# A change to a kernel

A Trainium2 kernel in Tile. Each change is traced through the code before it is run; then its result is given, and at the end why.

## The inputs

From the reference program:

~~~python
D_MODEL = 1024
BATCH = 1
SEQ = 1024
DEPTH = 2
GRID_W = 64
CTX_LEN = 256
EPS = 1e-6
HEAD_DIM = 64
ROPE_BASE = 10000.0
HG_HEADS = 4
HG_DK = 64
HG_DV = 64
HG_QK = HG_HEADS * HG_DK
HG_WIDTH = HG_HEADS * HG_DV
HG_CHUNK = 16
ATT_HEADS = 8
ATT_KV_HEADS = 2
ATT_GROUP = ATT_HEADS // ATT_KV_HEADS
ATT_WIDTH = ATT_HEADS * HEAD_DIM
ATT_KV_WIDTH = ATT_KV_HEADS * HEAD_DIM
WINDOW = 128
ATT_BLOCK = 128
LRU_WIDTH = 256
LRU_BLOCKS = 4
LRU_BLOCK = LRU_WIDTH // LRU_BLOCKS
LRU_C = 8.0
LRU_CONV = 4
LRU_CONV_LEFT = 2
D_FF = 2816
FFN_CONV = 3
MIX_WIDTH = HG_WIDTH + ATT_WIDTH + LRU_WIDTH
IN_SPLITS = (HG_QK, HG_QK, HG_QK, HG_WIDTH, HG_WIDTH, ATT_WIDTH, ATT_KV_WIDTH, ATT_KV_WIDTH, LRU_WIDTH, LRU_WIDTH)
IN_WIDTH = sum(IN_SPLITS)
kernel_name = 'hybrid_hgrn2_swa_rglru_dit_block'
_drawn_inputs = setup_inputs
def setup_inputs(seed: int = 0) -> dict:
    key = jax.random.key(seed)
    ks = jax.random.split(key, 26)
    f32 = jnp.float32
    def nrm(k, shape, scale):
        return jax.random.normal(k, shape, f32) * scale
    d = D_MODEL
    u = jax.random.uniform(ks[18], (DEPTH, 2, LRU_WIDTH), f32, 0.9, 0.999)
    a_base = u ** (1.0 / LRU_C)
    return {
        'x': nrm(ks[0], (BATCH, SEQ, d), 1.0),
        'c': nrm(ks[1], (BATCH, d), 1.0),
        'ctx': nrm(ks[2], (BATCH, CTX_LEN, d), 1.0),
        'c_ctx': nrm(ks[3], (d,), 1.0),
        'ada_w': nrm(ks[4], (DEPTH, d, 6 * d), 0.5 * d ** -0.5),
        'ada_b': nrm(ks[5], (DEPTH, 6 * d), 0.01),
        'norm_mix_g': 1.0 + nrm(ks[6], (DEPTH, d), 0.1),
        'norm_ffn_g': 1.0 + nrm(ks[7], (DEPTH, d), 0.1),
        'w_in': nrm(ks[8], (DEPTH, d, IN_WIDTH), d ** -0.5),
        'hg_lb_raw': 1.0 + nrm(ks[9], (DEPTH, HG_QK), 0.5),
        'hg_norm_g': 1.0 + nrm(ks[10], (DEPTH, HG_WIDTH), 0.1),
        'att_sink': nrm(ks[11], (DEPTH, ATT_HEADS), 0.5),
        'lru_conv_w': nrm(ks[12], (DEPTH, LRU_CONV, LRU_WIDTH), LRU_CONV ** -0.5),
        'lru_conv_b': nrm(ks[13], (DEPTH, LRU_WIDTH), 0.01),
        'lru_w_r': nrm(ks[14], (DEPTH, 2, LRU_BLOCKS, LRU_BLOCK, LRU_BLOCK), LRU_BLOCK ** -0.5),
        'lru_b_r': nrm(ks[15], (DEPTH, 2, LRU_WIDTH), 0.01),
        'lru_w_i': nrm(ks[16], (DEPTH, 2, LRU_BLOCKS, LRU_BLOCK, LRU_BLOCK), LRU_BLOCK ** -0.5),
        'lru_b_i': nrm(ks[17], (DEPTH, 2, LRU_WIDTH), 0.01),
        'lru_lambda': jnp.log(a_base) - jnp.log1p(-a_base),
        'w_out': nrm(ks[19], (DEPTH, MIX_WIDTH, d), MIX_WIDTH ** -0.5),
        'ffn_w_up': nrm(ks[20], (DEPTH, d, 2 * D_FF), d ** -0.5),
        'ffn_conv_w': nrm(ks[21], (DEPTH, FFN_CONV, 2 * D_FF), FFN_CONV ** -0.5),
        'ffn_conv_b': nrm(ks[22], (DEPTH, 2 * D_FF), 0.01),
        'ffn_w_down': nrm(ks[23], (DEPTH, D_FF, d), D_FF ** -0.5),
        'final_norm_g': 1.0 + nrm(ks[24], (d,), 0.1),
    }
def setup_inputs(seed=0):
    import zlib
    import numpy as np
    out = dict(_drawn_inputs(seed))
    spreads = {}
    factors = {'hg_lb_raw': 8.0,
     'hg_norm_g': 4.181,
     'att_sink': 22.424,
     'lru_conv_b': 3.281,
     'lru_b_r': 64.0,
     'lru_b_i': 39.556,
     'ffn_conv_b': 8.0}
    for name, (base, spread) in spreads.items():
        noise = np.random.default_rng([zlib.crc32(name.encode()), seed]).standard_normal(out[name].shape)
        drawn = base * np.exp(spread * noise) if base else spread * noise
        out[name] = jnp.asarray(drawn.astype(out[name].dtype))
    for name, factor in factors.items():
        out[name] = (out[name] * factor).astype(out[name].dtype)
    return out
~~~

## The kernel

This version passes the check below. Parts that the changes do not touch are left out, as marked.

~~~python
from contextlib import ExitStack
import numpy as np
import concourse.bass as bass
import concourse.tile as tile
from concourse import mybir
from concourse._compat import with_exitstack
F32 = mybir.dt.float32
F32R = mybir.dt.float32r
BF16 = mybir.dt.bfloat16
U8 = mybir.dt.uint8
AF = mybir.ActivationFunctionType
ALU = mybir.AluOpType
PSUM = bass.MemoryType.PSUM
DRAM = bass.MemoryType.DRAM
P = 128
D = 1024
KT = 8
T = 1024
C = 256
TT = T + C
DEPTH = 2
EPS = 1e-6
DFF = 2816
NF = DFF // P
INW = 2816
O_Q, O_FF, O_FB, O_I, O_G = 0, 256, 512, 768, 1024
O_AQ, O_AK, O_AV, O_LX, O_LY = 1280, 1792, 1920, 2048, 2304
N4, N2, N1 = 33, 8, 25
def _consts():
    ident = np.eye(P, dtype=np.float32)
    ones = np.full((P, P), 1.0 / D, np.float32)
    blk = np.kron(np.eye(2, dtype=np.float32), np.full((64, 64), 1.0 / 64, np.float32))
# ... lines 33 to 39 left out
    diag = np.tile(s[:, None] == t[None, :], (1, 2)).astype(np.float32)
    i = np.arange(P)
    band = np.stack([np.where(i[None, :] >= i[:, None], 0.0, 1e30),
                     np.where(i[None, :] <= i[:, None], 0.0, 1e30)], 1).astype(np.float32)
    cf = np.concatenate([ident, ones, blk, rot, diag, band.reshape(P, 256)], 1).astype(np.float32)
    lv = np.stack([((s[:, None] // m) ^ 1) == (t[None, :] // m) for m in (1, 2, 4, 8, 16, 32)], 1)
    lv = np.tile(lv, (1, 1, 2)).astype(np.float32)
    inv = (np.float32(10000.0) ** (-np.arange(16, dtype=np.float32) / np.float32(16))).astype(np.float32)
    r = np.repeat(np.arange(T // 64, dtype=np.float32), 64)
    col = np.tile(np.arange(64, dtype=np.float32), T // 64)
    ang = np.concatenate([r[:, None] * inv, col[:, None] * inv], 1).astype(np.float32)
    ang = np.tile(ang, (1, 4)).T.astype(np.float64)
    cs = np.stack([np.cos(ang), np.sin(ang)], 1).astype(np.float32)
    return {"cf": cf, "lv": lv, "cs": np.ascontiguousarray(cs)}
PE_ENGINE = mybir.EngineType.PE
ACT_ENGINE = mybir.EngineType.Activation
POOL_ENGINE = mybir.EngineType.Pool
SP_ENGINE = mybir.EngineType.SP
LN_EXP = "natural_log_exp_and_others"
class InOrder:
    def __init__(self, tc, engine):
        self.tc, self.engine, self.last = tc, engine, None
    def __enter__(self):
        self.n0 = len(self.tc.nc.cur_bb.bb.instructions)
    def __exit__(self, *a):
        dep = mybir.DependencyInfo(mybir.DependencyClass.NoSync, mybir.DependencyReason.DATA)
        for i in self.tc.nc.cur_bb.bb.instructions[self.n0:]:
            if i.engine == self.engine:
                if self.last is not None:
                    self.tc.add_manual_dep(i, self.last, dep, reason="order")
                self.last = i.name
@with_exitstack
def tile_dit(ctx: ExitStack, tc: tile.TileContext, x, c, ctxt, c_ctx, ada_w, ada_b, norm_mix_g, norm_ffn_g,
             w_in, hg_lb_raw, hg_norm_g, att_sink, lru_conv_w, lru_conv_b, lru_w_r, lru_b_r, lru_w_i,
             lru_b_i, lru_lambda, w_out, ffn_w_up, ffn_conv_w, ffn_conv_b, ffn_w_down, final_norm_g,
             cf, lv, cs, out, dbg=None):
    nc = tc.nc
    V, S, G, PE = nc.vector, nc.scalar, nc.gpsimd, nc.tensor
    mult, add, sub = ALU.mult, ALU.add, ALU.subtract
    const = ctx.enter_context(tc.tile_pool(name="const", bufs=1))
    gp = ctx.enter_context(tc.tile_pool(name="gp", bufs=1))
    pp = ctx.enter_context(tc.tile_pool(name="pp", bufs=2, space=PSUM))
    dp = ctx.enter_context(tc.tile_pool(name="dp", bufs=1, space=DRAM))
    def ps(name):
        return pp.tile([P, 1024], F32, tag="a", name=name, bufs=2)
    def pb1(name):
        return pp.tile([P, 512], F32, tag="b", name=name, bufs=4)
    def L(name, dt=F32):
        return gp.tile([P, 1024], dt, tag="h4", name=name, bufs=N4)
    def H2(name, dt=F32):
        return gp.tile([P, 512], dt, tag="h2", name=name, bufs=N2)
    def X(name, dt=F32):
        return gp.tile([P, C], dt, tag="h1", name=name, bufs=N1)
    def wtile(tag, name, dt, bufs=2):
        return gp.tile([P, 1024], dt, tag=tag, name=name, bufs=bufs)
    def tiny(name, shape, bufs):
        return gp.tile(shape, F32, tag=name, name=name, bufs=bufs)
    def tap(name, ap):
        if dbg is not None and name in dbg:
            G.dma_start(out=dbg[name], in_=ap)
    cft = const.tile([P, 896], F32, name="cft")
    nc.sync.dma_start(out=cft, in_=cf)
    ident, ones, blk, rot = (cft[:, i * P:(i + 1) * P] for i in range(4))
    diag = cft[:, 512:640]
    lvt = const.tile([P, 6, P], U8, name="lvt")
    lvf = L("lvf")[:, 0:768].rearrange("p (a b) -> p a b", a=6)
    nc.sync.dma_start(out=lvf, in_=lv)
    V.tensor_copy(out=lvt, in_=lvf)
    bft = const.tile([P, 3, P], BF16, name="bft")
    S.copy(out=bft[:, 0, :], in_=ident)
    S.copy(out=bft[:, 1:3, :], in_=cft[:, 640:896].rearrange("p (a b) -> p a b", a=2))
    identb = bft[:, 0, :]
    sink = const.tile([P, DEPTH, 8], F32, name="sink")
    nc.sync.dma_start(out=sink, in_=att_sink.partition_broadcast(P))
    nsink = const.tile([P, DEPTH, 8], F32, name="nsink")
    S.mul(out=nsink, in_=sink, mul=-1.0)
    rows = {}
    def pack(items):
        n = sum(a.shape[0] for _, a in items)
        rt = H2("rt")[:, 0:P]
        o = 0
        for _, a in items:
            nc.sync.dma_start(out=rt[o:o + a.shape[0], :], in_=a)
            o += a.shape[0]
        p_ = pb1("rps")
        PE.transpose(out=p_[:, 0:n], in_=rt[0:n, :], identity=ident[0:n, 0:n])
        ct = const.tile([P, n], F32, name="col_" + items[0][0])
        V.tensor_copy(out=ct, in_=p_[:, 0:n])
        o = 0
        for nm, a in items:
            rows[nm] = ct[:, o:o + a.shape[0]]
            o += a.shape[0]
    def rv(a, s_):
        return a.rearrange(s_, p=P)
    pack([("c", rv(c, "b (k p) -> (b k) p")), ("cc", rv(c_ctx, "(k p) -> k p")),
          ("ada_b", rv(ada_b, "l (k p) -> (l k) p")), ("nm", rv(norm_mix_g, "l (k p) -> (l k) p"))])
    cl = const.tile([P, KT, 32], F32, name="cl")
    G.memset(cl, 0.0)
    S.activation(out=cl[:, :, 0], in_=rows["c"], func=AF.Silu)
    S.activation(out=cl[:, :, 1], in_=rows["cc"], func=AF.Silu)
    mod = [const.tile([P, 48, 2], F32, name=f"mod{l}") for l in range(DEPTH)]
    def ada_gen(l, t, al, order=None):
        pt = pb1("ada")
        for k in range(KT):
            for hf in range(2):
                wr = al()
                c0 = t * 2048 + hf * 1024
                with order or ExitStack():
                    nc.sync.dma_start(out=wr, in_=ada_w[l, k * P:(k + 1) * P, c0:c0 + 1024])
                for j in range(2):
                    q = 2 * hf + j
                    PE.matmul(out=pt[32 * q:32 * q + 32, 0:512], lhsT=cl[:, k, :], rhs=wr[:, j * 512:(j + 1) * 512],
                              start=(k == 0), stop=(k == KT - 1), tile_position=(0, 32 * q))
                if not (k == KT - 1 and hf == 1):
                    yield
        ev = H2("adaev")
        S.copy(out=ev, in_=pt[:, 0:512])
        pt = pb1("adat")
        for q4 in range(4):
            PE.transpose(out=pt[:, q4 * P:(q4 + 1) * P], in_=ev[:, q4 * P:(q4 + 1) * P], identity=ident)
        src = pt.rearrange("p (q j r) -> p j q r", q=4, j=4)[:, :, :, 0:2]
        b = rows["ada_b"][:, l * 48 + t * 16:l * 48 + t * 16 + 16]
        m_ = mod[l][:, t * 16:(t + 1) * 16, :].rearrange("p (j q) s -> p j q s", j=4)
        V.tensor_tensor(out=m_, in0=src,
                        in1=b.rearrange("p (j q) -> p j q", j=4).unsqueeze(3).to_broadcast([P, 4, 4, 2]), op=add)
        yield
    acol = {}
    def ada_fin(l, which):
        g = rows["nm"] if which == 0 else rows["nf"]
        a = const.tile([P, 2, KT], F32, name=f"acol{l}{which}")
        b0 = 8 + 24 * which
        for s_ in range(2):
            V.scalar_tensor_tensor(out=a[:, s_, :], in0=mod[l][:, b0:b0 + 8, s_], scalar=1.0,
                                   in1=g[:, l * 8:l * 8 + 8], op0=add, op1=mult)
        acol[l, which] = a
    epsc = const.tile([P, 1], F32, name="epsc")
    G.memset(epsc, EPS)
    def rsqrt(o, tmp, v, order):
        with order:
            S.preload_act_table_set(LN_EXP)
            S.activation(out=o, in_=v, func=AF.Ln, bias=epsc)
            S.activation(out=o, in_=o, func=AF.Exp, scale=-0.5)
        S.activation(out=tmp, in_=o, func=AF.Square)
        V.scalar_tensor_tensor(out=tmp, in0=v, scalar=EPS, in1=tmp, op0=add, op1=mult)
        V.tensor_scalar(out=tmp, in0=tmp, scalar1=-0.5, scalar2=1.5, op0=mult, op1=add)
        V.tensor_tensor(out=o, in0=o, in1=tmp, op=mult)
    def rms(ms, n):
        s_, o, t = (ms[:, i, 0:n] for i in range(3))
        with InOrder(tc, ACT_ENGINE):
            S.preload_act_table_set(LN_EXP)
            S.activation(out=o, in_=s_, func=AF.Ln, scale=1.0 / D, bias=epsc)
            S.activation(out=o, in_=o, func=AF.Exp, scale=-0.5)
        V.tensor_scalar(out=s_, in0=s_, scalar1=1.0 / D, scalar2=EPS, op0=mult, op1=add)
        V.tensor_tensor(out=t, in0=o, in1=o, op=mult)
        V.tensor_tensor(out=t, in0=t, in1=s_, op=mult)
        V.tensor_scalar(out=t, in0=t, scalar1=-0.5, scalar2=1.5, op0=mult, op1=add)
        V.tensor_tensor(out=o, in0=o, in1=t, op=mult)
    def rstd_of(xs, n):
        pm = pb1("pm")
        order = InOrder(tc, ACT_ENGINE)
        for k2 in range(4):
            sq = L("sq").rearrange("p (i n) -> p i n", i=2)[:, :, 0:n]
            for i in range(2):
                with order:
                    S.activation(out=sq[:, i, :], in_=xs[2 * k2 + i], func=AF.Square)
            V.tensor_tensor(out=sq[:, 0, :], in0=sq[:, 0, :], in1=sq[:, 1, :], op=add)
            PE.matmul(out=pm[:, 0:n], lhsT=ones, rhs=sq[:, 0, :], start=(k2 == 0), stop=(k2 == 3))
        rs = H2("rs")[:, 0:n]
        r2 = H2("r2")[:, 0:n]
        rsqrt(rs, r2, pm[:, 0:n], order)
        return rs
    def norm_block(xs, hi, lo, sl, l, which, s_):
        w = sl.stop - sl.start
        rs = []
        def step(k):
            A_ = acol[l, which][:, s_, k:k + 1]
            B_ = mod[l][:, 24 * which + k, s_:s_ + 1]
            hm = H2("hm")[:, 0:w]
            V.scalar_tensor_tensor(out=hm, in0=xs[k][:, sl], scalar=A_, in1=rs[0], op0=mult, op1=mult)
            S.activation(out=hi[k][:, sl], in_=hm, func=AF.Identity, bias=B_)
            V.scalar_tensor_tensor(out=lo[k][:, sl], in0=hm, scalar=B_, in1=hi[k][:, sl].bitcast(F32), op0=add, op1=sub)
        return [lambda: rs.append(rstd_of([a[:, sl] for a in xs], w))] + [lambda k=k: step(k) for k in range(KT)]
    def run(steps, n=1000):
        while n > 0 and steps:
            steps.pop(0)()
            n -= 1
    B0, B1, BC = slice(0, 512), slice(512, 1024), slice(0, C)
    def new_h(mk, pre):
        return [mk(f"{pre}h{k}", F32R) for k in range(KT)], [mk(f"{pre}l{k}", F32R) for k in range(KT)]
    def split(hi, lo, raw):
        S.copy(out=hi, in_=raw)
        V.tensor_tensor(out=lo, in0=raw, in1=hi.bitcast(F32), op=sub)
    def k8(t_):
        return t_.rearrange("p (k f) -> p k f", k=KT)
    def load_w(*srcs, ring="wr"):
        raw = wtile(ring, "wr", F32, 1)
        for ks, psl, fs, a in srcs:
            nc.sync.dma_start(out=k8(raw)[psl, ks, fs], in_=a)
        hi = wtile("wh", "wh", F32R)
        lo = wtile("wl", "wl", F32R)
        split(hi, lo, raw)
        return [k8(hi)[:, k, :] for k in range(KT)], [k8(lo)[:, k, :] for k in range(KT)]
    ALL = slice(None)
    def w_cols(w2, c0, n=P):
        return w2[:, c0:c0 + n].rearrange("(k p) f -> p k f", p=P)
    def mm3(o, wh, wl, hh, hl):
        nk = len(wh)
        for k in range(nk):
            for pi in range(3):
                PE.matmul(out=o, lhsT=wl[k] if pi == 2 else wh[k], rhs=hl[k] if pi == 1 else hh[k],
                          start=(k == 0 and pi == 0), stop=(k == nk - 1 and pi == 2))
    def cut(h, sl):
        return [a[:, sl] for a in h[0]], [a[:, sl] for a in h[1]]
    xpark = [dp.tile([P, KT, T], F32, name=f"xpark{i}") for i in range(DEPTH)]
    cpark = dp.tile([P, KT, C], F32, name="cpark")
    adas = []
    def ada_step(n):
        while n > 0 and adas:
            try:
                next(adas[0])
                n -= 1
            except StopIteration:
                adas.pop(0)
    order = InOrder(tc, SP_ENGINE)
    xl = [L(f"x{k}") for k in range(KT)]
    xc = [X(f"xc{k}") for k in range(KT)]
    xn = [L(f"n{k}") for k in range(KT)]
    xnc = [X(f"nc{k}") for k in range(KT)]
    rts = []
    for r in range(TT // P):
        rts.append(L("ld"))
        with order:
            nc.sync.dma_start(out=rts[r], in_=x[0, r * P:(r + 1) * P, :] if r < T // P else ctxt[0, (r - 8) * P:(r - 7) * P, :])
    for r0, n, xs, ns in ((0, 4, xl, xn), (4, 4, xl, xn), (8, 2, xc, xnc)):
        sl = slice(0, 256) if r0 == 8 else slice(r0 * P, (r0 + n) * P)
        ms = tiny("xst", [P, 3, 4], 3)
        def transposed(dst):
            for k in range(KT):
                pt = pb1("xt")
                for r in range(n):
                    PE.transpose(out=pt[:, r * P:(r + 1) * P], in_=rts[r0 + r][:, k * P:(k + 1) * P], identity=ident)
                (S.copy if k % 2 else V.tensor_copy)(out=dst[k][:, sl], in_=pt[:, 0:n * P])
        for r in range(n):
            jk = L("jk")
            S.activation(out=jk, in_=rts[r0 + r], func=AF.Square, accum_out=ms[:, 0, r:r + 1])
        transposed(xs)
        rms(ms, n)
        for r in range(n):
            V.tensor_scalar(out=rts[r0 + r], in0=rts[r0 + r], scalar1=ms[:, 1, r:r + 1], scalar2=None, op0=mult)
        transposed(ns)
    for _ in ada_gen(0, 0, lambda: L("aw"), order):
        pass
    ada_fin(0, 0)
    aring = [["wd"], 0]
    def ada_tile():
        aring[1] += 1
        return wtile(aring[0][aring[1] % len(aring[0])], "aw", F32, 1)
    adas += [ada_gen(l_, t_, ada_tile) for l_, t_ in ((0, 1), (0, 2), (1, 0), (1, 1), (1, 2))]
    hl, hc = new_h(L, "h"), new_h(X, "c")
    for xs, h, sl, s_ in ((xn, hl, B0, 0), (xn, hl, B1, 0), (xnc, hc, BC, 1)):
        for k in range(KT):
            A_, B_, a = acol[0, 0][:, s_, k:k + 1], mod[0][:, k, s_:s_ + 1], xs[k][:, sl]
            S.activation(out=h[0][k][:, sl], in_=a, func=AF.Identity, scale=A_, bias=B_)
            V.tensor_scalar(out=a, in0=a, scalar1=A_, scalar2=B_, op0=mult, op1=add)
            V.tensor_tensor(out=h[1][k][:, sl], in0=a, in1=h[0][k][:, sl].bitcast(F32), op=sub)
    porder = InOrder(tc, POOL_ENGINE)
    with porder:
        G.tensor_copy(out=tiny("pj", [P, 1], 1), in_=acol[0, 0][:, 0, 0:1])
        for k in range(KT):
            G.dma_start(out=xpark[0][:, k, :], in_=xl[k])
            G.dma_start(out=cpark[:, k, :], in_=xc[k])
    late = order
    with late:
        pack([("nf", rv(norm_ffn_g, "l (k p) -> (l k) p")),
              ("lb", rv(hg_lb_raw, "l (k p) -> (l k) p")), ("hn", rv(hg_norm_g, "l (k p) -> (l k) p")),
              ("lcw", rv(lru_conv_w, "l t (k p) -> (l t k) p")), ("lcb", rv(lru_conv_b, "l (k p) -> (l k) p")),
              ("lbr", rv(lru_b_r, "l d (k p) -> (l d k) p")), ("lbi", rv(lru_b_i, "l d (k p) -> (l d k) p")),
              ("lam", rv(lru_lambda, "l d (k p) -> (l d k) p")),
              ("fcb0", rv(ffn_conv_b[0], "(k p) -> k p"))])
        pack([("fcb1", rv(ffn_conv_b[1], "(k p) -> k p")), ("fcw00", rv(ffn_conv_w[0, 0], "(k p) -> k p"))])
        pack([("fcw01", rv(ffn_conv_w[0, 1], "(k p) -> k p")), ("fcw02", rv(ffn_conv_w[0, 2], "(k p) -> k p"))])
        pack([("fcw10", rv(ffn_conv_w[1, 0], "(k p) -> k p")), ("fcw11", rv(ffn_conv_w[1, 1], "(k p) -> k p"))])
        pack([("fcw12", rv(ffn_conv_w[1, 2], "(k p) -> k p"))])
    lbt = const.tile([P, 6, 2], F32, name="lbt")
    r0, r1 = rows["lb"][:, 0:2], rows["lb"][:, 2:4]
    V.tensor_tensor(out=lbt[:, 0, :], in0=r0, in1=r1, op=ALU.max)
    V.tensor_tensor(out=lbt[:, 1, :], in0=r0, in1=lbt[:, 0, :], op=sub)
    V.tensor_tensor(out=lbt[:, 2, :], in0=r1, in1=lbt[:, 0, :], op=sub)
    S.activation(out=lbt[:, 1:3, :], in_=lbt[:, 1:3, :], func=AF.Exp)
    V.tensor_tensor(out=lbt[:, 3, :], in0=lbt[:, 1, :], in1=lbt[:, 2, :], op=add)
    V.reciprocal(out=lbt[:, 3, :], in_=lbt[:, 3, :])
    V.tensor_tensor(out=lbt[:, 4, :], in0=lbt[:, 2, :], in1=lbt[:, 3, :], op=mult)
    V.tensor_scalar(out=lbt[:, 5, :], in0=lbt[:, 4, :], scalar1=-1.0, scalar2=1.0, op0=mult, op1=add)
    lb, oml = lbt[:, 4, :], lbt[:, 5, :]
    lam = const.tile([P, 5, 8], F32, name="lam")
    V.tensor_scalar(out=lam[:, 0, :], in0=rows["lam"], scalar1=-1.0, scalar2=0.0, op0=mult, op1=ALU.max)
    S.activation(out=lam[:, 1, :], in_=rows["lam"], func=AF.Abs)
    S.activation(out=lam[:, 1, :], in_=lam[:, 1, :], func=AF.Exp, scale=-1.0)
    S.activation(out=lam[:, 2, :], in_=lam[:, 1, :], func=AF.Ln, bias=1.0)
    V.tensor_tensor(out=lam[:, 0, :], in0=lam[:, 0, :], in1=lam[:, 2, :], op=add)
    V.tensor_scalar(out=lam[:, 3, :], in0=lam[:, 0, :], scalar1=8.0, scalar2=None, op0=mult)
    V.tensor_scalar(out=lam[:, 4, :], in0=lam[:, 0, :], scalar1=-8.0, scalar2=None, op0=mult)
    UN = ((0, C), (C, 512), (C + 512, 512))
    KVN = ({c_: c_ + 1 for c_ in range(9)}, {1: 0, 0: 9, **{c_: c_ - 1 for c_ in range(3, 10)}})
    def hsl(hd):
        return slice(64 * hd, 64 * hd + 64)
    def vw(t_, off, dims):
        return bass.AP(t_.tensor, t_.offset + off, [list(t_.ap[0])] + [list(d) for d in dims])
    def sel(t_, m, w, q0, n):
        return vw(t_, q0, [(2 * m, n // (2 * m)), (w + m, 2), (1, m)])
    def mixers(l, hl, hc):
        want = l < DEPTH - 1
        W = w_in[l]
        def proj(srcs, lat=True, cx=True):
            wh, wl = load_w(*srcs)
            pl = pc = None
            if lat:
                pl = ps("pl")
                for b in (B0, B1):
                    mm3(pl[:, b], wh, wl, *cut(hl, b))
            if cx:
                pc = pb1("pc")[:, 0:C]
                mm3(pc, wh, wl, *cut(hc, BC))
            ada_step(2)
            return pl, pc
        def pr(c0, **kw):
            return proj([(ALL, ALL, ALL, w_cols(W, c0))], **kw)
        wiv = []
        for k0 in range(0, KT, 2):
            raw, hi, lo = (f_[:, 0:768].rearrange("p (k f) -> p k f", k=2) for f_ in (L("ivr"), L("ivh", F32R), L("ivl", F32R)))
            rows_ = W[k0 * P:(k0 + 2) * P]
            with late if l == 0 else ExitStack():
                nc.sync.dma_start(out=raw[:, :, 0:256], in_=rows_[:, O_I:O_I + 256].rearrange("(k p) f -> p k f", p=P))
                nc.sync.dma_start(out=raw[:, :, 256:384], in_=rows_[:, O_AV:O_AV + P].rearrange("(k p) f -> p k f", p=P))
            split(hi, lo, raw)
            wiv += [(hi[:, i, :], lo[:, i, :]) for i in range(2)]
        it = [H2("itc"), L("it1"), L("it2")]
        it = [a.rearrange("p (c f) -> p c f", f=256) for a in it]
        vtl, vtc = L("vt").rearrange("p (c f) -> p c f", f=P), X("vtc").rearrange("p (c f) -> p c f", f=P)
        def vt(ch):
            return vtc[:, ch, :] if ch < 2 else vtl[:, ch - 2, :]
        for ch in list(range(2, 10)) + [0, 1]:
            hh, t0 = (hc, ch * P) if ch < 2 else (hl, (ch - 2) * P)
            po = pb1("iv")
            for k in range(KT):
                for pi in range(3):
                    PE.matmul(out=po[:, 0:384], lhsT=hh[1 if pi == 1 else 0][k][:, t0:t0 + P],
                              rhs=wiv[k][1 if pi == 2 else 0], start=(k == 0 and pi == 0), stop=(k == 7 and pi == 2))
            S.copy(out=it[(ch + 2) // 4][:, ch if ch < 2 else (ch - 2) % 4, :], in_=po[:, 0:256])
            V.tensor_copy(out=vt(ch), in_=po[:, 256:384])
        def hg_in(p):
            fk = L("FKc").rearrange("p (a t) -> p a t", a=4)
            F2 = [fk[:, 0:2, :]] + [L("F2").rearrange("p (d t) -> p d t", d=2) for _ in range(2)]
            K2 = [fk[:, 2:4, :]] + [L("K2").rearrange("p (d t) -> p d t", d=2) for _ in range(2)]
            def srcs_of(pl, pc):
                return [pc, pl[:, B0], pl[:, B1]]
            for d, o_ in ((0, O_FF), (1, O_FB)):
                pl, pc = pr(o_ + p * P)
                for g, a in enumerate(srcs_of(pl, pc)):
                    S.activation(out=F2[g][:, d, :], in_=a, func=AF.Sigmoid)
                    S.activation(out=K2[g][:, d, :], in_=a, func=AF.Sigmoid, scale=-1.0)
                    if l > 0:
                        V.tensor_scalar(out=F2[g][:, d, :], in0=F2[g][:, d, :], scalar1=oml[:, p:p + 1],
                                        scalar2=lb[:, p:p + 1], op0=mult, op1=add)
            pl, pc = pr(O_Q + p * P, cx=want)
            qpl = L("qp")
            qp = [X("qpc") if want else None, qpl[:, B0], qpl[:, B1]]
            for g, a in enumerate(srcs_of(pl, pc)):
                if a is None:
                    continue
                sg = H2("sg")[:, 0:UN[g][1]]
                S.activation(out=sg, in_=a, func=AF.Sigmoid)
                if l > 0:
# ... lines 413 to 419 left out
        def hg_scan(p, F2, K2, qp):
            oSl, oSc = L("oS"), (X("oSc") if want else None)
            oS = [oSc, oSl[:, B0], oSl[:, B1]]
            STl = L("ST").rearrange("p (d c e) -> p d c e", d=2, e=64)
            STc = X("STc").rearrange("p (d c e) -> p d c e", d=2, e=64)
            def ST(d, ch):
                return STc[:, d, ch, :] if ch < 2 else STl[:, d, ch - 2, :]
            Tc, Q2 = {}, [None] * 3
            for g in (1, 2, 0):
# ... lines 429 to 431 left out
                f2, k2, q_ = F2[g], K2[g], qp[g]
                hasq = q_ is not None
                def scores(kw, view, across=0):
                    z = qz[zi[0] % 2]
                    zi[0] += 1
                    for hd in range(2):
                        o_ = z[hsl(hd), hd, 0:w]
                        if len(view.shape) == 4:
                            o_ = o_.rearrange("p (b h i) -> p b h i", h=2, i=view.shape[3])
                        S.copy(out=o_, in_=view[hsl(hd)])
                    pv = pb1("hd").rearrange("p (c f) -> p c f", f=P)[:, 0:nch]
                    for ci in range(nch):
                        for hf in range(2):
                            b = ci * P + (hf ^ across) * 64
                            PE.matmul(out=pv[64 * hf:64 * hf + 64, ci, :].rearrange("p (h t) -> p h t", h=2), lhsT=kw(ci, hf),
                                      rhs=z[:, :, b:b + 64], start=True, stop=True)
                    return pv
                if hasq:
                    q2 = (L("Q2") if g else H2("Q2"))[:, 0:2 * w].rearrange("p (d t) -> p d t", d=2)
                    Q2[g] = q2
                    V.tensor_tensor(out=q2[:, 1, :], in0=q_, in1=f2[:, 0, :], op=mult)
                    V.tensor_tensor(out=q2[:, 0, :], in0=q_, in1=f2[:, 1, :], op=mult)
                    kd = H2("kd")[:, 0:w]
                    V.tensor_tensor(out=kd, in0=k2[:, 0, :], in1=k2[:, 1, :], op=add)
                    Sx = (L("Sx") if g else H2("Sx"))[:, 0:2 * w].rearrange("p (c o f) -> p c o f", o=2, f=P)
                    pv = scores(lambda ci, hf: kd[:, ci * P + hf * 64:ci * P + hf * 64 + 64], q_)
                    V.tensor_tensor(out=Sx[:, :, 0, :], in0=pv, in1=diag.unsqueeze(1).to_broadcast([P, nch, P]), op=mult)
                Tm = f2
                m = 1
                for li in range(7):
                    nm_ = w // m
                    nb = nm_ // 2
                    if hasq and m < 64:
                        ks = H2("ks")[:, 0:w]
                        S.copy(out=ks.rearrange("p (b h i) -> p b h i", h=2, i=m), in_=sel(k2, m, w, 0, w))
                        pv = scores(lambda ci, hf: ks[:, ci * P + hf * 64:ci * P + hf * 64 + 64], sel(q2, m, w, 0, w))
                        V.copy_predicated(out=Sx[:, :, 0, :], mask=lvt[:, li, :].unsqueeze(1).to_broadcast([P, nch, P]), data=pv)
                    elif hasq:
                        pv = scores(lambda ci, hf: k2[:, hf, ci * P + hf * 64:ci * P + hf * 64 + 64],
                                    sel(q2, m, w, 0, w), 1)
                        S.copy(out=Sx[:, :, 1, :], in_=pv)
                    if hasq:
                        tq = vw(Tm, nm_ + 1, [(2, nb), (-(nm_ + 1), 2), (0, m)])
# ... lines 475 to 477 left out
                    if m < 64:
                        Tn = (H2 if nm_ > C else X)("Tn")[:, 0:nm_].rearrange("p (d t) -> p d t", d=2)
                    else:
                        Tn = tiny("tc", [P, 2, 4], 6)[:, :, 0:nch]
                    V.tensor_tensor(out=Tn, in0=Tm[:, :, 0::2], in1=Tm[:, :, 1::2], op=mult)
                    Tm = Tn
                    m *= 2
                Tc[g] = Tm
                if hasq:
                    po = [pb1("ho") for _ in range(2)]
                    for ci in range(nch):
                        for hd in range(2):
                            for hf in range(2):
                                v_ = it[g][hsl(hf), ci, (2 * p + hd) * 64:(2 * p + hd) * 64 + 64]
                                s_ = Sx[hsl(hf), ci, :, hd * 64:hd * 64 + 64]
                                o_ = po[hf][hsl(hd), ci * P:(ci + 1) * P]
                                PE.matmul(out=o_.rearrange("p (o t) -> p o t", o=2), lhsT=v_,
                                          rhs=s_ if hf == 0 else s_[:, ::-1, :], start=True, stop=True)
                    S.copy(out=oS[g], in_=po[0][:, 0:w])
                    V.tensor_tensor(out=oS[g], in0=oS[g], in1=po[1][:, 0:w], op=add)
                kt = (L if g else H2)("kt")[:, 0:2 * w].rearrange("p (d f) -> p d f", d=2)
                for d in range(2):
                    po = pb1("kt")
                    for ci in range(nch):
                        PE.transpose(out=po[:, ci * P:(ci + 1) * P], in_=k2[:, d, ci * P:(ci + 1) * P], identity=ident)
                    S.copy(out=kt[:, d, :], in_=po[:, 0:w])
                po = pb1("kv")
                pv = po[:, 0:2 * nch * 64].rearrange("p (d c e) -> p d c e", d=2, e=64)
                for d in range(2):
                    cis = [ci for ci in range(nch) if ch0 + ci in KVN[d]]
                    for ci in cis:
                        for hd in range(2):
                            PE.matmul(out=pv[hsl(hd), d, ci, :], lhsT=kt[:, d, ci * P + 64 * hd:ci * P + 64 * hd + 64],
                                      rhs=it[g][:, ci, (2 * p + hd) * 64:(2 * p + hd) * 64 + 64], start=True, stop=True)
                    if g == 0:
                        for ci in cis:
                            S.copy(out=ST(d, KVN[d][ci]), in_=pv[:, d, ci, :])
                    else:
                        a, n = cis[0], len(cis)
                        b = KVN[d][ch0 + a] - 2
                        S.copy(out=STl[:, d, b:b + n, :], in_=pv[:, d, a:a + n, :])
            def dec(d, ch):
                g = 0 if ch < 2 else 1 + (ch - 2) // 4
                ci = ch - UN[g][0] // P
                return Tc[g][:, d, ci:ci + 1]
            for d, order in ((0, list(range(10))), (1, [1, 0] + list(range(9, 1, -1)))):
                for a, b in zip(order[1:], order[2:]):
                    V.scalar_tensor_tensor(out=ST(d, b), in0=ST(d, a), scalar=dec(d, a), in1=ST(d, b), op0=mult, op1=add)
            for g, (t0, w) in enumerate(UN):
                if Q2[g] is None:
                    continue
                po = pb1("hi")
                for ci in range(w // P):
                    ch = t0 // P + ci
                    ds = [d for d in range(2) if ch != (0, 1)[d]]
                    for d in ds:
                        for hd in range(2):
                            PE.matmul(out=po[hsl(hd), ci * P:(ci + 1) * P], lhsT=ST(d, ch)[hsl(hd)],
                                      rhs=Q2[g][hsl(hd), 1 - d, ci * P:(ci + 1) * P], start=(d == ds[0]), stop=(d == ds[-1]))
                V.tensor_tensor(out=oS[g], in0=oS[g], in1=po[:, 0:w], op=add)
            return oS
        ypl = dp.tile([P, 4, T], F32, name=f"ypl{l}")
        ypc = dp.tile([P, 4, C], F32, name=f"ypc{l}")
        def hg_out(p):
            pl, pc = pr(O_G + p * P, cx=want)
            for g, a in enumerate((pc, pl[:, B0], pl[:, B1])):
                if a is None:
                    continue
                w = UN[g][1]
                gs, o2, rr = H2("gs")[:, 0:w], H2("o2")[:, 0:w], H2("rr")[:, 0:w]
                o_ = oSs[p][g]
                S.activation(out=gs, in_=a, func=AF.Sigmoid)
                V.scalar_tensor_tensor(out=gs, in0=a, scalar=rows["hn"][:, 2 * l + p:2 * l + p + 1], in1=gs, op0=mult, op1=mult)
                order = InOrder(tc, ACT_ENGINE)
                with order:
                    S.activation(out=o2, in_=o_, func=AF.Square)
                pm = pb1("pm2")
                PE.matmul(out=pm[:, 0:w], lhsT=blk, rhs=o2, start=True, stop=True)
# ... lines 556 to 571 left out
        order = InOrder(tc, ACT_ENGINE)
        def act(**kw):
            with order:
                S.activation(**kw)
        for p in range(2):
            pl, pc = pr(O_LX + p * P)
            def cw(j):
                i = (l * 4 + j) * 2 + p
                return rows["lcw"][:, i:i + 1]
# ... lines 581 to 590 left out
            R_, I_, H_, A_ = {}, {}, {}, {}
# ... lines 592 to 633 left out
        qsp = dp.tile([P, 10, 8, P], F32, name=f"qsp{l}")
# ... lines 635 to 637 left out
        def roped(pl, b):
            a = H2("ra")
            S.copy(out=a, in_=pl[:, b])
            pr_ = pb1("rot")
            PE.matmul(out=pr_, lhsT=rot, rhs=a, start=True, stop=True)
            t2, r = H2("rb"), H2("rc")
            V.tensor_tensor(out=t2, in0=pr_, in1=snt[:, b], op=mult)
            G.tensor_tensor(out=r, in0=a, in1=cst[:, b], op=mult)
            V.tensor_tensor(out=r, in0=r, in1=t2, op=add)
            return r
        KH, KL = [[None] * 2 for _ in range(2)], [[None] * 2 for _ in range(2)]
# ... lines 649 to 676 left out
        def att_keys(qb):
            return [] if qb < 2 else list(range(max(2, qb - 1), min(10, qb + 2)))
        order, porder = InOrder(tc, PE_ENGINE), InOrder(tc, POOL_ENGINE)
# ... lines 680 to 755 left out
        LT, LP = 6, 11
        pvs, done = [], set()
        def att_load(g_):
            if g_ < len(grp):
                qb, kv = grp[g_]
                qt = H2("qt", F32R).rearrange("p (h t) -> p h t", t=P)
                with porder:
                    G.dma_start(out=qt, in_=qsp[:, qb, 4 * kv:4 * kv + 4])
                qts[qb, kv] = qt
# ... lines 765 to 787 left out
        for s_ in range(4):
# ... lines 789 to 791 left out
        s_ = 4
# ... lines 793 to 810 left out
    def project_out(l, y, xl, xc):
        yl, yc, ya = y
        W = w_out[l]
        def one(m, wh, wl, o, t0, w):
            for ci, c0 in enumerate(range(0, w, 256)):
                for ki, k in enumerate((2, 3, 4, 5)):
# ... lines 817 to 844 left out
    def ffn(l, h, xs, hc_, xc, last=False):
        WU, WD = ffn_w_up[l], ffn_w_down[l]
        u_, acts, wd = {}, {}, {}
        jobs = [(0, h, T)] + ([(1, hc_, C)] if hc_ is not None else [])
        def up_w(f, val):
            return load_w((ALL, ALL, ALL, w_cols(WU, (f + NF * val) * P)))
# ... lines 851 to 855 left out
            def cw(j):
                return rows[f"fcw{l}{j}"][:, col:col + 1]
# ... lines 858 to 887 left out
        def load_down(f):
            raw = wtile("wd", "dr", F32, 1)
            nc.sync.dma_start(out=raw, in_=WD[f * P:(f + 1) * P, :])
            dh, dl = L("dh", F32R), L("dl", F32R)
            split(dh, dl, raw)
            wd[f] = (dh, dl)
        def down(fs, s_, b):
            w = b.stop - b.start
            x_ = xc if s_ else xs
            for m in range(KT):
                c_ = slice(m * P, (m + 1) * P)
                po = pb1("pd")[:, 0:w]
                mm3(po, [wd[f][0][:, c_] for f in fs], [wd[f][1][:, c_] for f in fs],
                    [acts[s_, f][0][:, b] for f in fs], [acts[s_, f][1][:, b] for f in fs])
                V.scalar_tensor_tensor(out=x_[m][:, b], in0=po, scalar=mod[l][:, 40 + m, s_:s_ + 1], in1=x_[m][:, b],
                                       op0=mult, op1=add)
                yield m
# ... lines 905 to 923 left out
    def norm_final(r):
        pt = ps("fo")
        for k in range(KT):
            PE.transpose(out=pt[:, k * P:(k + 1) * P], in_=xl[k][:, r * P:(r + 1) * P], identity=ident)
        ot = L("ot")
        ms = tiny("xst", [P, 3, 4], 3)
        S.activation(out=ot, in_=pt, func=AF.Square, accum_out=ms[:, 0, 0:1])
        rms(ms, 1)
        V.scalar_tensor_tensor(out=ot, in0=pt, scalar=ms[:, 1, 0:1], in1=fing, op0=mult, op1=mult)
        nc.sync.dma_start(out=out[0, r * P:(r + 1) * P, :], in_=ot)
# ... lines 934 to 936 left out
        xl = [L(f"x{k}") for k in range(KT)]
        xc = [X(f"xc{k}") for k in range(KT)] if want else None
# ... lines 939 to 949 left out
        f_ = ffn(l, h2, xl, h2c, xc, not want)
# ... lines 951 to 982 left out
_INS = ['x', 'c', 'ctx', 'c_ctx', 'ada_w', 'ada_b', 'norm_mix_g', 'norm_ffn_g', 'w_in', 'hg_lb_raw', 'hg_norm_g',
        'att_sink', 'lru_conv_w', 'lru_conv_b', 'lru_w_r', 'lru_b_r', 'lru_w_i', 'lru_b_i', 'lru_lambda', 'w_out',
        'ffn_w_up', 'ffn_conv_w', 'ffn_conv_b', 'ffn_w_down', 'final_norm_g']
_OUTS = [((1, 1024, 1024), 'float32')]
def kernel(**inputs):
# ... lines 988 to 994 left out
    for name in _INS:
        a = _np.ascontiguousarray(inputs[name])
        arrays[f"in_{name}_dram"] = a
        args.append(nc.dram_tensor(f"in_{name}_dram", a.shape, _mybir.dt.from_np(a.dtype), kind="ExternalInput").ap())
    for name, a in _consts().items():
        arrays[f"const_{name}_dram"] = a
        args.append(nc.dram_tensor(f"const_{name}_dram", a.shape, _mybir.dt.from_np(a.dtype), kind="ExternalInput").ap())
    for i, (shape, dtype) in enumerate(_OUTS):
        dt = _mybir.dt.from_np(_np.dtype(dtype))
        args.append(nc.dram_tensor(f"out_{i}_dram", shape, dt, kind="ExternalOutput").ap())
# ... lines 1005 to 1010 left out
~~~

## The check

Each version is built for the chip and then run in the instruction-level simulator with its race detector on. The run must end, and the outputs must be finite and agree with the reference within bounds. A version can fail by a data race, a semaphore race, a deadlock, NaN or inf, wrong values, a read of memory that it has not written, or a refusal by the build. The simulator fills memory that was never written with NaN and refuses most reads of bytes that still belong to an earlier tile. Tile gives a tile its slot at its first write; tiles of one tag take their slots in the order in which the code first writes them, while other ready work may be reordered; a deadlock over slots is found when the kernel is built.

## Change 1, to the kernel above

~~~diff
--- before.py
+++ after.py
@@ -98,21 +98,9 @@
         if dbg is not None and name in dbg:
             G.dma_start(out=dbg[name], in_=ap)
     cft = const.tile([P, 896], F32, name="cft")
-    nc.sync.dma_start(out=cft, in_=cf)
+    nc.sync.dma_start(out=cft[:, 0:P], in_=cf[:, 0:P])
     ident, ones, blk, rot = (cft[:, i * P:(i + 1) * P] for i in range(4))
     diag = cft[:, 512:640]
-    lvt = const.tile([P, 6, P], U8, name="lvt")
-    lvf = L("lvf")[:, 0:768].rearrange("p (a b) -> p a b", a=6)
-    nc.sync.dma_start(out=lvf, in_=lv)
-    V.tensor_copy(out=lvt, in_=lvf)
-    bft = const.tile([P, 3, P], BF16, name="bft")
-    S.copy(out=bft[:, 0, :], in_=ident)
-    S.copy(out=bft[:, 1:3, :], in_=cft[:, 640:896].rearrange("p (a b) -> p a b", a=2))
-    identb = bft[:, 0, :]
-    sink = const.tile([P, DEPTH, 8], F32, name="sink")
-    nc.sync.dma_start(out=sink, in_=att_sink.partition_broadcast(P))
-    nsink = const.tile([P, DEPTH, 8], F32, name="nsink")
-    S.mul(out=nsink, in_=sink, mul=-1.0)
     rows = {}
     def pack(items):
         n = sum(a.shape[0] for _, a in items)
@@ -183,10 +171,11 @@
         V.scalar_tensor_tensor(out=tmp, in0=v, scalar=EPS, in1=tmp, op0=add, op1=mult)
         V.tensor_scalar(out=tmp, in0=tmp, scalar1=-0.5, scalar2=1.5, op0=mult, op1=add)
         V.tensor_tensor(out=o, in0=o, in1=tmp, op=mult)
-    def rms(ms, n):
+    def rms(ms, n, order=None):
         s_, o, t = (ms[:, i, 0:n] for i in range(3))
-        with InOrder(tc, ACT_ENGINE):
-            S.preload_act_table_set(LN_EXP)
+        with order or InOrder(tc, ACT_ENGINE):
+            if order is None:
+                S.preload_act_table_set(LN_EXP)
             S.activation(out=o, in_=s_, func=AF.Ln, scale=1.0 / D, bias=epsc)
             S.activation(out=o, in_=o, func=AF.Exp, scale=-0.5)
         V.tensor_scalar(out=s_, in0=s_, scalar1=1.0 / D, scalar2=EPS, op0=mult, op1=add)
@@ -260,55 +249,101 @@
                 n -= 1
             except StopIteration:
                 adas.pop(0)
-    order = InOrder(tc, SP_ENGINE)
+    late, sact = InOrder(tc, SP_ENGINE), InOrder(tc, ACT_ENGINE)
+    onec = const.tile([P, P], F32, name="onec")
+    G.memset(onec, 1.0)
+    with sact:
+        S.preload_act_table_set(LN_EXP)
     xl = [L(f"x{k}") for k in range(KT)]
     xc = [X(f"xc{k}") for k in range(KT)]
-    xn = [L(f"n{k}") for k in range(KT)]
-    xnc = [X(f"nc{k}") for k in range(KT)]
-    rts = []
-    for r in range(TT // P):
+    jk = L("jk")
+    rts, rss = [], []
+    def load_x():
+        r = len(rts)
         rts.append(L("ld"))
-        with order:
-            nc.sync.dma_start(out=rts[r], in_=x[0, r * P:(r + 1) * P, :] if r < T // P else ctxt[0, (r - 8) * P:(r - 7) * P, :])
-    for r0, n, xs, ns in ((0, 4, xl, xn), (4, 4, xl, xn), (8, 2, xc, xnc)):
-        sl = slice(0, 256) if r0 == 8 else slice(r0 * P, (r0 + n) * P)
+        with late:
+            nc.sync.dma_start(out=rts[r], in_=x[0, r * P:(r + 1) * P, :] if r < 8 else ctxt[0, (r - 8) * P:(r - 7) * P, :])
+    def take_x(r0, n, dst, sl):
         ms = tiny("xst", [P, 3, 4], 3)
-        def transposed(dst):
-            for k in range(KT):
-                pt = pb1("xt")
-                for r in range(n):
-                    PE.transpose(out=pt[:, r * P:(r + 1) * P], in_=rts[r0 + r][:, k * P:(k + 1) * P], identity=ident)
-                (S.copy if k % 2 else V.tensor_copy)(out=dst[k][:, sl], in_=pt[:, 0:n * P])
         for r in range(n):
-            jk = L("jk")
-            S.activation(out=jk, in_=rts[r0 + r], func=AF.Square, accum_out=ms[:, 0, r:r + 1])
-        transposed(xs)
-        rms(ms, n)
+            with sact:
+                S.activation(out=jk, in_=rts[r0 + r], func=AF.Square, accum_out=ms[:, 0, r:r + 1])
+        rms(ms, n, sact)
+        dg = H2("dg")[:, 0:n * P]
         for r in range(n):
-            V.tensor_scalar(out=rts[r0 + r], in0=rts[r0 + r], scalar1=ms[:, 1, r:r + 1], scalar2=None, op0=mult)
-        transposed(ns)
-    for _ in ada_gen(0, 0, lambda: L("aw"), order):
+            V.tensor_scalar(out=dg[:, r * P:(r + 1) * P], in0=ident, scalar1=ms[:, 1, r:r + 1], scalar2=None, op0=mult)
+        for k in range(KT):
+            pt = pb1("xt")
+            for r in range(n):
+                PE.transpose(out=pt[:, r * P:(r + 1) * P], in_=rts[r0 + r][:, k * P:(k + 1) * P], identity=ident)
+            (S.copy if k % 2 else V.tensor_copy)(out=dst[k][:, sl], in_=pt[:, 0:n * P])
+        pr_ = pb1("rsb")[:, 0:n * P]
+        PE.matmul(out=pr_, lhsT=onec, rhs=dg, start=True, stop=True)
+        rs = H2("rsb")[:, 0:n * P]
+        S.copy(out=rs, in_=pr_)
+        rss.append(rs)
+    def first_h(h, xs, sl, off, rs, s_):
+        for k in range(KT):
+            A_, B_ = acol[0, 0][:, s_, k:k + 1], mod[0][:, k, s_:s_ + 1]
+            hm = H2("hm")[:, 0:sl.stop - sl.start]
+            V.scalar_tensor_tensor(out=hm, in0=xs[k][:, sl], scalar=A_, in1=rs[:, sl.start - off:sl.stop - off], op0=mult, op1=mult)
+            S.activation(out=h[0][k][:, sl], in_=hm, func=AF.Identity, bias=B_)
+            V.scalar_tensor_tensor(out=h[1][k][:, sl], in0=hm, scalar=B_, in1=h[0][k][:, sl].bitcast(F32), op0=add, op1=sub)
+    for _ in range(8):
+        load_x()
+    first = ada_gen(0, 0, lambda: L("aw"), late)
+    take_x(0, 4, xl, B0)
+    take_x(4, 4, xl, B1)
+    for _ in first:
         pass
     ada_fin(0, 0)
+    def load_iv(W, order):
+        o_ = []
+        for k0 in range(0, KT, 2):
+            raw, hi, lo = (f_[:, 0:768].rearrange("p (k f) -> p k f", k=2) for f_ in (L("ivr"), L("ivh", F32R), L("ivl", F32R)))
+            rows_ = W[k0 * P:(k0 + 2) * P]
+            with order:
+                nc.sync.dma_start(out=raw[:, :, 0:256], in_=rows_[:, O_I:O_I + 256].rearrange("(k p) f -> p k f", p=P))
+                nc.sync.dma_start(out=raw[:, :, 256:384], in_=rows_[:, O_AV:O_AV + P].rearrange("(k p) f -> p k f", p=P))
+            split(hi, lo, raw)
+            o_ += [(hi[:, i, :], lo[:, i, :]) for i in range(2)]
+        return o_, raw
+    hl = new_h(L, "h")
+    first_h(hl, xl, slice(0, 256), 0, rss[0], 0)
+    wiv0, last_raw = load_iv(w_in[0], late)
+    load_x()
+    load_x()
+    first_h(hl, xl, slice(256, 512), 0, rss[0], 0)
+    first_h(hl, xl, B1, 512, rss[1], 0)
+    take_x(8, 2, xc, BC)
+    hc = new_h(X, "c")
+    first_h(hc, xc, BC, 0, rss[2], 1)
     aring = [["wd"], 0]
     def ada_tile():
         aring[1] += 1
         return wtile(aring[0][aring[1] % len(aring[0])], "aw", F32, 1)
     adas += [ada_gen(l_, t_, ada_tile) for l_, t_ in ((0, 1), (0, 2), (1, 0), (1, 1), (1, 2))]
-    hl, hc = new_h(L, "h"), new_h(X, "c")
-    for xs, h, sl, s_ in ((xn, hl, B0, 0), (xn, hl, B1, 0), (xnc, hc, BC, 1)):
-        for k in range(KT):
-            A_, B_, a = acol[0, 0][:, s_, k:k + 1], mod[0][:, k, s_:s_ + 1], xs[k][:, sl]
-            S.activation(out=h[0][k][:, sl], in_=a, func=AF.Identity, scale=A_, bias=B_)
-            V.tensor_scalar(out=a, in0=a, scalar1=A_, scalar2=B_, op0=mult, op1=add)
-            V.tensor_tensor(out=h[1][k][:, sl], in0=a, in1=h[0][k][:, sl].bitcast(F32), op=sub)
     porder = InOrder(tc, POOL_ENGINE)
     with porder:
-        G.tensor_copy(out=tiny("pj", [P, 1], 1), in_=acol[0, 0][:, 0, 0:1])
+        G.tensor_copy(out=tiny("pj", [P, 1], 1), in_=last_raw[:, 0, 0:1])
         for k in range(KT):
             G.dma_start(out=xpark[0][:, k, :], in_=xl[k])
             G.dma_start(out=cpark[:, k, :], in_=xc[k])
-    late = order
+    with late:
+        nc.sync.dma_start(out=cft[:, P:896], in_=cf[:, P:896])
+    lvt = const.tile([P, 6, P], U8, name="lvt")
+    lvf = L("lvf")[:, 0:768].rearrange("p (a b) -> p a b", a=6)
+    sink = const.tile([P, DEPTH, 8], F32, name="sink")
+    with late:
+        nc.sync.dma_start(out=lvf, in_=lv)
+        nc.sync.dma_start(out=sink, in_=att_sink.partition_broadcast(P))
+    V.tensor_copy(out=lvt, in_=lvf)
+    bft = const.tile([P, 3, P], BF16, name="bft")
+    S.copy(out=bft[:, 0, :], in_=ident)
+    S.copy(out=bft[:, 1:3, :], in_=cft[:, 640:896].rearrange("p (a b) -> p a b", a=2))
+    identb = bft[:, 0, :]
+    nsink = const.tile([P, DEPTH, 8], F32, name="nsink")
+    S.mul(out=nsink, in_=sink, mul=-1.0)
     with late:
         pack([("nf", rv(norm_ffn_g, "l (k p) -> (l k) p")),
               ("lb", rv(hg_lb_raw, "l (k p) -> (l k) p")), ("hn", rv(hg_norm_g, "l (k p) -> (l k) p")),
@@ -364,15 +399,7 @@
             return pl, pc
         def pr(c0, **kw):
             return proj([(ALL, ALL, ALL, w_cols(W, c0))], **kw)
-        wiv = []
-        for k0 in range(0, KT, 2):
-            raw, hi, lo = (f_[:, 0:768].rearrange("p (k f) -> p k f", k=2) for f_ in (L("ivr"), L("ivh", F32R), L("ivl", F32R)))
-            rows_ = W[k0 * P:(k0 + 2) * P]
-            with late if l == 0 else ExitStack():
-                nc.sync.dma_start(out=raw[:, :, 0:256], in_=rows_[:, O_I:O_I + 256].rearrange("(k p) f -> p k f", p=P))
-                nc.sync.dma_start(out=raw[:, :, 256:384], in_=rows_[:, O_AV:O_AV + P].rearrange("(k p) f -> p k f", p=P))
-            split(hi, lo, raw)
-            wiv += [(hi[:, i, :], lo[:, i, :]) for i in range(2)]
+        wiv = wiv0 if l == 0 else load_iv(W, ExitStack())[0]
         it = [H2("itc"), L("it1"), L("it2")]
         it = [a.rearrange("p (c f) -> p c f", f=256) for a in it]
         vtl, vtc = L("vt").rearrange("p (c f) -> p c f", f=P), X("vtc").rearrange("p (c f) -> p c f", f=P)
~~~

### Trace

1. Diff, hunk by hunk.
- The `cft` load shrinks to columns 0:128. The `lvt`, `lvf`, `bft`, `sink` and `nsink` block leaves the head.
- `rms` gains `order` and preloads the table only when `order` is None.
- The start block is rewritten. `onec` is new, `xn`/`xnc` are gone, and one shared `jk` (tag h4) serves all squares. `load_x` takes h4 "ld" tiles. `take_x` uses `dg` and `rsb` (h2) and PSUM tag b. `first_h` uses `hm` (h2).
- `load_iv` takes `ivr`, `ivh`, `ivl` (h4) and is called before the last two `load_x()`. `pj` now reads `last_raw`.
- The constant loads come after the parks.
- `mixers` uses `wiv0` for layer 0.

2. Constants. `ident` is `cft[:, 0:128]`, exactly the part loaded early; `pack`, `ada_gen`, `take_x` and `dg` use only that. `ones`, `blk`, `rot`, `diag` and the band columns come from 128:896, written by `cft[:, P:896]`. The printed uses of these stand in `rstd_of`, `hg_scan`, `hg_out`, `roped` and the `bft` copy, all coded later. `lvt`, `sink` and `nsink` are also written before the mixers code. No printed read precedes its write.

3. New arithmetic. `onec` is all ones and `dg` holds n diagonal blocks, so `lhsT=onec` gives every partition the row of rstd values: width 512 or 256, one PSUM bank, fp32, start and stop both True. `hm` = x·A·rs, then `hi` = hm + B and `lo` = (hm + B) − hi. The offsets are `sl.start - off`: 256 − 0 in the second call, 512 − 512 for B1. These agree with shapes of `rss[0]` and `rss[1]`, both 512 wide. `rms` writes `ms[:, 1, :]` before the `dg` reads. The values hold.

4. Activation order. `sact` holds the one preload, then Squares, Ln and Exp in code order. Each dependency in that chain runs forward (squares, then Ln over the same `ms`), so the chain alone makes no cycle. It does tie Ln of a group to its last Square, which depends on the group's last "ld".

5. h4 slots, opening phase. Does the start fit in N4 = 33? First writes in code order: ld0..ld7 (8), `jk` (9), x0..x7 (17), then 16 "aw" tiles: 33. The "ld" slots go free after the transposes and the "aw" slots after their matmuls. It fits.

6. h4 slots, `first_h(hl, xl, slice(0, 256), ...)`. It first writes h0, l0 through h7, l7: 16 tiles. Live afterwards, with ld0..7 and the aw tiles gone: xl 8, `jk` 1 (still to be written by `take_x(8, 2, xc, BC)`), hl 16. That is 25, leaving 8.

7. h4 slots, `load_iv`. Per trip the first writes are `ivr`, `ivh`, `ivl`; `ivr` goes free after `split`, while hi and lo stay for `wiv0`.
- Trip 0: 26, 27, 28, then 27 after `ivr` goes.
- Trip 1: peak 30, then 29.
- Trip 2: peak 32, then 31.
- Trip 3: `ivr` 32, `ivh` 33, `ivl` would be the 34th.
So the last `ivl` needs something released. Could an x tile go?

8. Release of x tiles. Each xl tile is read by three `first_h` calls and by `G.dma_start(out=xpark[0][:, k, :], in_=xl[k])`. The remaining two latent `first_h` calls take no new h4 slots, only `hm`, so they can run. The park is chained in `porder`: `pj`, x0, xc0, x1, xc1, and so on. `pj` reads `last_raw`, the trip 3 `ivr`, which has its slot and gets its DMA. So `pj` can run, then the park of x0, and x0 is released. `ivl` of trip 3 takes that slot. The worry of step 7 is survivable if the scheduler reaches ahead to the parks.

9. After that. `split` ends and trip 3's `ivr` goes free. Live: x1..x7 = 7, `jk` = 1, hl = 16, ivh and ivl = 8; total 32. `load_x()` for ld8 takes the 33rd. `load_x()` for ld9 needs a 34th. Which of the 33 can go?
- x1: its park follows `G.dma_start(out=cpark[:, 0, :], in_=xc[0])` through the `porder` edge. xc0 is written by the copy of `pt[:, 0:n * P]`, with n = 2, whose bank holds transposes of both `rts[8]` and `rts[9]`. It needs ld9. The same holds for x2..x7, later in the chain.
- `jk`: its last access is the Square over `rts[9]`. It needs ld9.
- ld8: released after all eight k transposes reading it. The "xt" banks number four with tag b, and a bank can be freed only by a copy that also needs ld9's transpose. It stays in place.
- ivh, ivl: read in `mixers` by `for ch in list(range(2, 10)) + [0, 1]`. Chunks 0 and 1 use `hc`, which comes from `first_h(hc, xc, BC, ...)`, hence from xc and ld9. Every `wiv[k]` is used in chunks 0 and 1, so none of the 8 goes.
- hl: read by `proj` and the `po` loop in `mixers`. The first `hg_in` projections need further weight and output work coded later, and the `po` copies write `it1` and `it2`, h4 tiles first written after ld9 in the tag's order. hl stays.

10. Does the order within the tag help? ld8 and ld9 are first written after trip 3's `ivr`, both by code and by the `late` chain on SP, and no h4 tile that would free others comes between. Could the earlier opening freed slots be undercounted? At ld9 every one of the 33 named tiles has a later access (for `jk` a write, for the others a read), so the sum 7 + 1 + 16 + 8 + 1 = 33 is a full list. If no x0 park is placed early, the stop comes sooner, at `ivl` of trip 3, with `xl` 8 + `jk` 1 + hl 16 + iv 6 + `ivr` + `ivh` = 33. Either way ld9 waits for a slot whose holders wait for ld9.

11. Old code compared. It loaded all ten "ld" tiles before hl and iv, so xc existed when the parks came and the chain could run through; the closing condition was thus removed by this change.

12. Other places. h2 with N2 = 8: the `rsb` tiles of two groups stay until their `first_h` calls, `dg` and `hm` are transient, so 8 suffice. PSUM "rsb" shares tag b, one bank each, evacuated by the following copy. `mixers` for l = 1 calls `load_iv(W, ExitStack())[0]`, and a bare ExitStack re-entered four times with nothing pushed is harmless. Left-out lines in `hg_in`, `hg_scan` and others do not bear on slots at this point.

13. Weighing. The one fault found is a circular wait for h4 slots among ld9, `jk`, ld8, x1..x7 and the iv tiles, certain on every schedule: 34 tiles are needed at once against 33. It would be met while the build allocates slots, before any number is computed. Forecast: a deadlock found at build.

Verdict before the run: it deadlocks (chance of passing: 4 in 100).

### Result

The version deadlocked.

~~~text
DeadlockException: Deadlock detected!
Tile aw_1038 (needed by I-1039, InstDMACopy from kernel.py::136) is waiting for a slot of tag 'wd' of pool 'gp' (bufs=1); all of that tag's slots are held by aw_1034.
Tile ld_416 (needed by I-417, InstDMACopy from kernel.py::265) is waiting for a slot of tag 'h4' of pool 'gp' (bufs=33); all of that tag's slots are held by hh0_338, hh1_339, hh2_340, hh3_341, hh4_342, hh5_343, hh6_344, hh7_345, hl0_346, hl1_347, hl2_348, hl3_349, hl4_350, hl5_351, hl6_352, hl7_353, ivh_387, ivh_394, ivh_401, ivh_408, ivl_388, ivl_395, ivl_402, ivl_409, jk_107, ld_414, x1_92, x2_93, x3_94, x4_95, x5_96, x6_97, x7_98.
Tile wr_1836 (needed by I-1837, InstDMACopy from kernel.py::226) is waiting for a slot of tag 'wr' (without tag= or offset=, a tile's tag is its name) of pool 'gp' (bufs=1); all of that tag's slots are held by wr_1142.
Tile wh_1144 (needed by I-1146, InstTensorCopy from kernel.py::219) is waiting for a slot of tag 'wh' (without tag= or offset=, a tile's tag is its name) of pool 'gp' (bufs=2); all of that tag's slots are held by wh_1050, wh_955.
Tile xt_511 (needed by I-512, InstMatmult from kernel.py::278) is waiting for a slot of tag 'b' of pool 'pp' (bufs=4); all of that tag's slots are held by xt_495, xt_499, xt_503, xt_507.
If the tiles on a line above must be live at the same time, raise bufs= for their tag or give some of them another tag.
  line 1032, in kernel: with _tile.TileContext(nc) as tc:
~~~

## Trying a fix

Step 9 found it: `ld_416` is ld9, and its 33 holders are the 16 `hl` tiles, eight iv halves, `jk_107`, `ld_414` and x1 to x7. Coding both `load_x()` calls before `load_iv` lets `take_x(8, 2, xc, BC)` release three holders.

~~~diff
--- before.py
+++ after.py
@@ -311,7 +311,7 @@
     hl = new_h(L, "h")
     first_h(hl, xl, slice(0, 256), 0, rss[0], 0)
-    wiv0, last_raw = load_iv(w_in[0], late)
     load_x()
     load_x()
+    wiv0, last_raw = load_iv(w_in[0], late)
     first_h(hl, xl, slice(256, 512), 0, rss[0], 0)
     first_h(hl, xl, B1, 512, rss[1], 0)
~~~

Before the iv tiles, x 8, `jk` 1, `hl` 16 and two ld make 27 of 33. The last context square and transposes need no further h4 tile, so ld8, ld9 and `jk` go free. The last iv trip then peaks at 24 + 6 + 3 = 33, with no park needed. Both moved loads stay in the `late` chain, in code order. The remaining risk is a second fault in later or left-out lines that the deadlock hid. Chance of passing: 86 in 100.

The patched version passed the check.

Of the 33 holders that the message names, `take_x(8, 2, xc, BC)` itself releases two, `jk_107` and `ld_414`; the third tile that it frees is ld9, which was the waiting tile. The run confirms that loading the last two "ld" tiles before `load_iv` removes the circular wait and that no second fault stood behind it. It does not measure the `h4` peak that the forecast counted, and the patched version was not run on a chip. The patch cures the fault. It gives up the change's placing of the layer 0 iv loads ahead of the two context loads in the `late` chain; the rest of the change stays.

## Why change 1 failed

A new tile waits until a slot of its tag is free, as the message states, and a release that needs the waiting tile never comes. The kernel above was protected because it coded all ten "ld" loads and their transposes before any iv tile; when the parks came due, every `xc` tile could be written without a further `h4` slot.

On a chip. The build stops while the instructions are being ordered, so no program exists and nothing reaches a chip.

The trace in hindsight. Step 9 decided it: its list agrees with the message's holders one for one. Step 8's open doubt is settled: x0 was parked and released, since it is absent from the list and `ivl_409` holds a slot. So the earlier stop in step 10, at trip 3's `ivl`, did not occur. Step 10 is wrong that such a stop would also be a circular wait on ld9: the release of x0 needs `pj`, which reads trip 3's `ivr`, the park of x0 and the latent `first_h` calls, and none of these needs ld9 or that `ivl`. Step 9's account of the xt banks is borne out by the four held `xt` tiles. The tag h2, which step 12 weighed, has no line in the message, and the patched version passed with `N2` unchanged.

To carry over. When a prefetch that keeps tiles until much later is moved ahead of the last input loads in the same tag, list every holder at the last load and check whether its release, through an order chain such as the Pool parks, needs that very load.
